# A change to a kernel

A Trainium2 kernel in Tile for eight cores. Each change is traced through the code before it is run; then its result is given, and at the end why.

## The inputs

From the reference program:

~~~python
D_MODEL = 1024
BATCH = 1
SEQ = 256
DEPTH = 2
D_CONV = D_MODEL
CONV_GROUPS = 8
SHORT_CONV_K = 3
D_RNN = D_MODEL
RNN_HEADS = 4
RNN_HEAD_DIM = D_RNN // RNN_HEADS
RNN_CONV_K = 4
LRU_C = 8.0
N_BRANCH = 2
D_FF = 2816
D_IN = 3 * D_CONV + 2 * D_RNN + N_BRANCH * D_MODEL
SPLITS = (D_CONV, 2 * D_CONV, 3 * D_CONV, 3 * D_CONV + D_RNN, 3 * D_CONV + 2 * D_RNN)
ALPHA = (2.0 * DEPTH) ** 0.25
BETA = (8.0 * DEPTH) ** -0.25
LN_EPS = 1e-5
kernel_name = "hybrid_shortconv_rglru_macaron_deepnorm"
_drawn_inputs = setup_float32
def setup_float32(seed: int = 0) -> dict:
    key = jax.random.key(0)
    ks = jax.random.split(key, 20)
    f32 = jnp.float32
    nrm = lambda k, shape, scale: jax.random.normal(k, shape, f32) * scale
    x = jax.random.normal(ks[0], (BATCH, SEQ, D_MODEL), f32)
    w_in = nrm(ks[1], (DEPTH, D_MODEL, D_IN), D_MODEL ** -0.5)
    b_merge = nrm(ks[2], (DEPTH, N_BRANCH * D_MODEL), 0.1)
    sc_w = nrm(ks[3], (DEPTH, SHORT_CONV_K, D_CONV), SHORT_CONV_K ** -0.5)
    rc_w = nrm(ks[4], (DEPTH, RNN_CONV_K, D_RNN), RNN_CONV_K ** -0.5)
    rc_b = nrm(ks[5], (DEPTH, D_RNN), 0.02)
    rg_w = nrm(ks[6], (DEPTH, 2, RNN_HEADS, RNN_HEAD_DIM, RNN_HEAD_DIM), RNN_HEAD_DIM ** -0.5)
    rg_b = nrm(ks[7], (DEPTH, 2, D_RNN), 0.1)
    u = jax.random.uniform(ks[8], (DEPTH, D_RNN), f32, 0.9, 0.999)
    s_a = u ** (1.0 / LRU_C)
    a_param = jnp.log(s_a) - jnp.log1p(-s_a)
    w_out_conv = nrm(ks[9], (DEPTH, D_CONV, D_MODEL), D_CONV ** -0.5)
    w_out_rnn = nrm(ks[10], (DEPTH, D_RNN, D_MODEL), D_RNN ** -0.5)
    w_o = nrm(ks[11], (DEPTH, D_MODEL, D_MODEL), BETA * D_MODEL ** -0.5)
    ffn_w1 = nrm(ks[12], (DEPTH, 2, D_MODEL, 2 * D_FF), D_MODEL ** -0.5)
    ffn_w2 = nrm(ks[13], (DEPTH, 2, D_FF, D_MODEL), BETA * D_FF ** -0.5)
    ln_g = 1.0 + nrm(ks[14], (DEPTH, 3, D_MODEL), 0.02)
    ln_b = nrm(ks[15], (DEPTH, 3, D_MODEL), 0.02)
    return {"x": x, "w_in": w_in, "b_merge": b_merge, "sc_w": sc_w, "rc_w": rc_w,
            "rc_b": rc_b, "rg_w": rg_w, "rg_b": rg_b, "a_param": a_param,
            "w_out_conv": w_out_conv, "w_out_rnn": w_out_rnn, "w_o": w_o,
            "ffn_w1": ffn_w1, "ffn_w2": ffn_w2, "ln_g": ln_g, "ln_b": ln_b}
def setup_float32(seed=0):
    import zlib
    import numpy as np
    out = dict(_drawn_inputs(seed))
    spreads = {}
    factors = {'b_merge': 5.035, 'rc_b': 3.927, 'rg_b': 8.0}
    for name, (base, spread) in spreads.items():
        noise = np.random.default_rng([zlib.crc32(name.encode()), seed]).standard_normal(out[name].shape)
        drawn = base * np.exp(spread * noise) if base else spread * noise
        out[name] = __import__('jax').numpy.asarray(drawn.astype(out[name].dtype))
    for name, factor in factors.items():
        out[name] = (out[name] * factor).astype(out[name].dtype)
    return out
def setup_inputs():
    return {k: jnp.asarray(v).astype(jnp.bfloat16) for k, v in setup_float32(0).items()}
~~~

## The kernel

This version passes the check below.

~~~python
import random
from concourse import mybir, bass
from concourse.masks import make_identity
BF = mybir.dt.bfloat16
F32 = mybir.dt.float32
I32 = mybir.dt.int32
ALU = mybir.AluOpType
AF = mybir.ActivationFunctionType
ALL = ("core_a", "core_b", "hbm")
PAIR = ("core_a", "core_b")
G8 = [list(range(8))]
D = 1024
DFF = 2816
FS = DFF // 8
ALPHA = 4.0 ** 0.25
EPS = 1e-5
ALPHA_HI = 1.4140625
MAGIC = float(0x5F3759DF)
C0, C1, C2 = 1.87661283, -1.25212918, 0.37551654
MM = 62
LV = 127
LEAD = 1700
TRIES = 0
class Null:
    def __getattr__(self, name):
        return self
    def __call__(self, *a, **k):
        return Null()
    def __getitem__(self, i):
        return self
    def __setitem__(self, i, v):
        pass
    def __enter__(self):
        return self
    def __exit__(self, *a):
        return False
    def __mul__(self, o):
        return self
    __add__ = __floordiv__ = __mod__ = __mul__
class Mark:
    def __init__(self, eng, fl):
        self.eng, self.fl = eng, fl
    def __getattr__(self, name):
        f = getattr(self.eng, name)
        def call(*a, **k):
            i = f(*a, **k)
            if self.fl.on:
                self.fl.marks.append((self.fl.end, i))
            return i
        return call
class Flow:
    def __init__(self, bias):
        self.bias = bias
        self.seen = []
        self.free = {}
        self.procs = []
        self.ev = {}
        self.n = 0
        self.cur = None
        self.fill = None
        self.on = False
        self.start = 0.0
        self.end = 0.0
        self.marks = []
        self.resv = {}
    def spawn(self, gen, vt=0.0, prio=0, h=None):
        self.n += 1
        c = self.cur
        name = (*c[7], c[8]) if c else (self.n,)
        if c:
            c[8] += 100
        p = [vt, prio, self.n, gen, None, h if h is not None else (c[5] if c else 0), 0.0, name, 0]
        self.procs.append(p)
        self._advance(p)
        self.cur = c
    def _advance(self, p):
        self.cur = p
        try:
            p[4] = next(p[3])
            p[8] += 1
            op = (p[7], p[8])
            self.seen.append(op)
            p[6] = self.bias.get(op, 0.0)
        except StopIteration:
            self.procs.remove(p)
    def fire(self, name, delay=0.0):
        self.ev[name] = self.cur[0] + delay
    def run(self):
        while self.procs:
            best = None
            for p in self.procs:
                r = p[4]
                if r[0] == "wait":
                    if r[1] not in self.ev:
                        continue
                    start = max(p[0], self.ev[r[1]])
                else:
                    start = max(p[0], self.free.get(r[0], 0.0))
                    if r[0] == "DMA" and len(r) > 3:
                        for t in sorted(self.resv.values()):
                            if start + r[1] > t - r[3] and start < t + 700:
                                start = t + 730
                key = (start + p[6], p[1], p[5], p[0], p[2])
                if best is None or key < best[0]:
                    best = (key, start, p)
            assert best is not None, [p[4] for p in self.procs]
            _, start, p = best
            r = p[4]
            if r[0] == "wait":
                p[0] = start
            else:
                eng, dur = r[0], r[1]
                self.start = start
                late = 0
                if eng == "PE" and self.fill:
                    late = self.fill(self.free.get("PE", 0.0), start, dur)
                    dur += late
                self.free[eng] = self.end = start + dur
                p[0] = start + (r[2] + late if len(r) > 2 else dur + 200)
            self._advance(p)
def input_shard_spec():
    return {
        "sc_w": (None, None, ALL),
        "rc_w": (None, None, PAIR),
        "rc_b": (None, PAIR),
        "rg_w": (None, None, PAIR, None, "hbm"),
        "rg_b": (None, None, ALL),
        "a_param": (None, ALL),
        "w_out_conv": (None, None, ALL),
        "w_out_rnn": (None, None, ALL),
        "w_o": (None, ALL, None),
        "ffn_w2": (None, None, ALL, None),
    }
def kernel(tc, ins, outs):
    body(tc, ins, outs[0], Flow(order()), True)
def timed(bias):
    fl = Flow(bias)
    try:
        body(Null(), Null(), Null(), fl, False)
    except AssertionError:
        return 1e9, fl.seen
    return max(fl.free.values()), fl.seen
def order():
    rng = random.Random(1)
    best = {}
    t, seen = timed(best)
    for _ in range(TRIES):
        bias = dict(best)
        for _ in range(rng.choice((1, 1, 2, 4))):
            op = rng.choice(seen)
            if op in bias and rng.random() < 0.5:
                del bias[op]
            else:
                bias[op] = rng.uniform(-350.0, 700.0)
        u, now = timed(bias)
        if u <= t:
            t, best, seen = u, bias, now
    return best
def body(tc, ins, out, fl, real):
    nc = tc.nc
    ds = bass.ds if real else Null()
    pid = nc.sync.partition_id()
    vpid = nc.vector.partition_id()
    gpid = nc.gpsimd.partition_id()
    V, S, P, T = Mark(nc.vector, fl), Mark(nc.scalar, fl), nc.gpsimd, Mark(nc.tensor, fl)
    Sync = mybir.DependencyInfo(mybir.DependencyClass.Sync, mybir.DependencyReason.DATA)
    E = mybir.EngineType
    with tc.sbuf_pool(name="w", bufs=1) as wp, tc.sbuf_pool(name="act", bufs=2) as ap, tc.psum_pool(
        name="ps", bufs=7
    ) as pp, tc.psum_pool(name="warm", bufs=1) as warmp, tc.manual_schedule(engines={E.PE, E.Activation, E.DVE, E.Pool, E.SP}):
        def bank(shape, dt=F32):
            return pp.tile(shape, dt, name="ps", tag="ps")
        wz = wp.tile([128, 512], BF, name="wz")
        V.memset(wz[:], 0.0)
        wps = warmp.tile([128, 512], F32, name="wps")
        cols = []
        def cold(t):
            n = 0
            for at, c in reversed(cols):
                if at <= t - 5100:
                    break
                if at < t - 1700:
                    n += c
            return n < 2900
        def recent(t):
            n = 0
            for at, c in reversed(cols):
                if at <= t - 3400:
                    break
                n += c
            return n
        def keep_warm(free, start, dur):
            t = free
            while t + (430 if cold(t) else 260) < start - 350:
                if recent(t) < 4200:
                    nc.tensor.matmul(wps[:], wz[:, 0:128], wz[:], start=True, stop=True)
                    cols.append((t, 512))
                t += 430 if cold(t) else 260
            cols.append((start + dur / 2, dur / MM * 128))
            return dur * 0.65 if cold(start) else 0
        mm = T.matmul
        def bias(dst, i):
            mm(dst, brow[:, i, :], one[:], start=True, stop=False)
        W1 = {(l, s): wp.tile([128, 2, 8, FS], BF, name=f"w1_{l}{s}") for l in (0, 1) for s in (0, 1)}
        xtok = [W1[1, 1][:, h].rearrange("p k c -> p (k c)")[:, 0:D] for h in (0, 1)]
        xin = ins["x"][0].rearrange("(h p) f -> p h f", p=128)
        nc.sync.dma_start(out=xtok[0], in_=xin[:, 0])
        apar = wp.tile([2, 128], BF, name="apar")
        nc.scalar.dma_start(out=apar[:], in_=ins["a_param"][:, :])
        nc.scalar.dma_start(out=xtok[1], in_=xin[:, 1])
        ident = wp.tile([128, 128], BF, name="ident")
        if real:
            make_identity(nc, ident[:])
        ones = wp.tile([128, 128], BF, name="ones")
        V.memset(ones[:], 1.0 / D)
        al = wp.tile([128, 2, 128], BF, name="al")
        ahi = ALPHA_HI
        V.tensor_scalar(al[:, 0], ident[:], ahi, None, ALU.mult)
        V.tensor_scalar(al[:, 1], ident[:], ALPHA - ahi, None, ALU.mult)
        prm1 = wp.tile([96, 128], BF, name="prm1")
        prm2 = wp.tile([36, 128], BF, name="prm2")
        P.memset(prm2[:], 0.0)
        nc.gpsimd.dma_start(out=prm1[0:48], in_=ins["ln_g"].rearrange("l i (t p) -> (l i t) p", p=128))
        nc.gpsimd.dma_start(out=prm1[48:96], in_=ins["ln_b"].rearrange("l i (t p) -> (l i t) p", p=128))
        nc.gpsimd.dma_start(out=prm2[0:16], in_=ins["rc_w"].rearrange("l i (t p) -> (l i t) p", p=128))
        nc.gpsimd.dma_start(out=prm2[20:26], in_=ins["sc_w"].rearrange("l i p -> (l i) p"))
        brow = wp.tile([128, 4, 128], BF, name="brow")
        P.memset(brow[:], 0.0)
        nc.gpsimd.dma_start(out=brow[0:1], in_=ins["rc_b"].rearrange("l (t p) -> (l t) p", p=128).unsqueeze(0))
        nc.gpsimd.dma_start(out=prm2[28:32], in_=ins["rg_b"].rearrange("l g p -> (l g) p"))
        nc.gpsimd.dma_start(
            out=prm2[32:36],
            in_=ins["b_merge"].rearrange("l (g c) -> (l g) c", g=2)[:, ds(gpid * 128, 128)],
        )
        one = wp.tile([128, 128], BF, name="one")
        V.memset(one[:], 1.0)
        W2, WIN, RG, WOC, WOR, WO = {}, {}, {}, {}, {}, {}
        for l in (0, 1):
            for s in (0, 1):
                W2[l, s] = wp.tile([128, 3, D], BF, name=f"w2_{l}{s}")
                V.memset(W2[l, s][0:32, 2, :], 0.0)
        def load(dur, name, dst, src):
            yield "DMA", dur, dur, 1 if fl.start < 30000 else 500
            i = nc.sync.dma_start(out=dst, in_=src)
            best = None
            for m in reversed(fl.marks):
                if fl.start > 9000 and m[0] <= fl.start - LEAD and (best is None or m[0] > best[0]):
                    best = m
            if best is not None:
                tc.add_manual_dep(i.ins, best[1].ins.name, Sync, reason="pace")
            if name is not None:
                fl.fire(name, 1000)
        def load_ffn(l, s):
            src = ins["ffn_w1"][l, s].rearrange("(k p) c -> p k c", p=128)
            n = 4 if (l, s) == (0, 0) else 2
            for gu in (0, 1):
                for k in range(0, 8, n):
                    yield from load(
                        275 * n,
                        ("w1", l, s, gu, k // 4 * 4) if (k + n) % 4 == 0 else None,
                        W1[l, s][:, gu, k : k + n, :],
                        src[:, k : k + n, ds(pid * FS + gu * DFF, FS)],
                    )
            src2 = ins["ffn_w2"][l, s]
            for k in (0, 1):
                yield from load(790, None, W2[l, s][:, k, :], src2[k * 128 : k * 128 + 128])
            yield from load(600, ("w2", l, s), W2[l, s][32:128, 2, :], src2[256:352])
        def load_mix(l):
            src = ins["w_in"][l].rearrange("(k p) c -> p k c", p=128)
            seg = {}
            WIN[l] = seg
            xr = wp.tile([128, 8, 256], BF, name=f"wxr{l}")
            seg["xe"], seg["xo"] = xr[:, :, 0:128], xr[:, :, 128:256]
            for k in (0, 4):
                yield from load(
                    800,
                    ("xe", l) if k else None,
                    xr[:, k : k + 4, :],
                    src[:, k : k + 4, ds((pid // 2) * 256 + 3 * D, 256)],
                )
            fl.fire(("xo", l), 1000)
            RG[l] = wp.tile([128, 2, 2, 128], BF, name=f"rg{l}")
            for g in (0, 1):
                yield from load(
                    370, ("rg", l) if g else None, RG[l][:, g], ins["rg_w"][l, g, 0].rearrange("(k p) c -> p k c", p=128)
                )
            for n, o in (("c", D), ("v", 2 * D), ("b", 0), ("y", 4 * D), ("ga", 5 * D), ("gb", 6 * D)):
                t = wp.tile([128, 8, 128], BF, name=f"w{n}{l}")
                seg[n] = t[:]
                for k in (0, 4):
                    yield from load(
                        730,
                        (n, l) if k else None,
                        t[:, k : k + 4, :],
                        src[:, k : k + 4, ds(pid * 128 + o, 128)],
                    )
            WOC[l] = wp.tile([128, 8, 128], BF, name=f"woc{l}")
            src = ins["w_out_conv"][l].rearrange("(k p) c -> p k c", p=128)
            for k in (0, 4):
                yield from load(730, ("woc", l) if k else None, WOC[l][:, k : k + 4], src[:, k : k + 4])
            WOR[l] = wp.tile([128, 8, 128], BF, name=f"wor{l}")
            src = ins["w_out_rnn"][l].rearrange("(k p) c -> p k c", p=128)
            for k in (0, 4):
                yield from load(730, ("wor", l) if k else None, WOR[l][:, k : k + 4], src[:, k : k + 4])
            WO[l] = wp.tile([128, D], BF, name=f"wo{l}")
            yield from load(760, ("wo", l), WO[l][:], ins["w_o"][l])
        def loader():
            yield from load_ffn(0, 0)
            yield from load_mix(0)
            yield from load_ffn(0, 1)
            yield from load_ffn(1, 0)
            yield from load_mix(1)
            yield from load_ffn(1, 1)
        A2A, AGX, UA, UB = {}, {}, {}, {}
        for h in (0, 1):
            UA[h] = wp.tile([128, 8, 128], BF, name=f"ua{h}")
            UB[h] = wp.tile([128, 8, 128], BF, name=f"ub{h}")
            for s in (0, 1, 2):
                for g in (0, 1):
                    A2A[s, h, g] = wp.tile([128, 8, 64], BF, name=f"a2a{s}{h}{g}")
                    AGX[s, h, g] = wp.tile([128, 8, 64], BF, name=f"agx{s}{h}{g}")
        shared = [t[:] for d in (A2A, AGX, UA, UB) for t in d.values()]
        sp = wp.tile([128, 2], F32, name="sp")
        tw = wp.tile([128, 1], F32, name="tw")
        cp4 = wp.tile([128, 2], F32, name="cp4")
        X, XHL = {}, {}
        GEN = {0: 0, 1: 0}
        lnp = wp.tile([128, 2, 2, 3, 8], F32, name="lnp")
        chp = wp.tile([128, 36], F32, name="chp")
        hb = wp.tile([128, 8], F32, name="hb")
        DSC = {l: wp.tile([128, 3, 128], BF, name=f"dsc{l}") for l in (0, 1)}
        DRC = {l: wp.tile([128, 2, 4, 128], BF, name=f"drc{l}") for l in (0, 1)}
        CV = {l: wp.tile([128, 2 + 256], BF, name=f"cv{l}") for l in (0, 1)}
        XB = {l: wp.tile([128, 2, 3 + 256], BF, name=f"xb{l}") for l in (0, 1)}
        for l in (0, 1):
            V.memset(CV[l][:, 0:2], 0.0)
            V.memset(XB[l][:, :, 0:3], 0.0)
        def start(h):
            yield "PE", 500, 800
            pt = bank([128, 8, 128], BF)
            for f in range(8):
                T.transpose(pt[:, f, :], xtok[h][:, f * 128 : (f + 1) * 128], ident[:])
            if h:
                pap = bank([128, 2], BF)
                T.transpose(pap[:], apar[:], ident[0:2, 0:2])
                S.activation(sp[:], pap[:], AF.Softplus, scale=-1.0)
                S.activation(tw[:], sp[:, 0:1], AF.Tanh)
                P.tensor_scalar(cp4[:], sp[:], 4.0, None, ALU.mult)
            X[h] = []
            for g in (0, 1):
                yield "V", 330, 330
                xg = ap.tile([128, 8, 64], BF, name=f"x0_{h}{g}", tag="as", bufs=6)
                V.tensor_copy(
                    xg[:].rearrange("p r (f j) -> p f r j", j=16),
                    pt[:, g * 4 : g * 4 + 4, :].rearrange("p f (r j) -> p f r j", j=16),
                )
                X[h].append(xg)
                fl.fire(("x", h, 0, g), 200)
            fl.spawn(start_res(h), fl.cur[0])
            yield from half(h)
        def start_res(h):
            yield "V", 200
            xa = ap.tile([128, 128], BF, name="xb", tag="xb", bufs=4)
            for g in (0, 1):
                V.tensor_copy(
                    xa[:, g * 64 : g * 64 + 64], X[h][g][:, ds(vpid, 1), :].rearrange("p a f -> p (a f)")
                )
            XHL[h] = (xa[:], None)
        def params():
            yield "PE", 250, 500
            pt = bank([128, 128], BF)
            T.transpose(pt[:, 0:36], prm2[:], ident[0:36, 0:36])
            pt1 = bank([128, 128], BF)
            T.transpose(pt1[:, 0:96], prm1[:], ident[0:96, 0:96])
            yield "V", 350
            V.tensor_copy(chp[:], pt[:, 0:36])
            V.tensor_scalar(hb[:], chp[:, 28:36], 0.5, None, ALU.mult)
            V.tensor_copy(lnp[:].rearrange("p a l i t -> p (a l i t)"), pt1[:, 0:96])
            fl.spawn(diags(), fl.cur[0])
        def diags():
            for l in (0, 1):
                if l:
                    yield "wait", ("ua", 0, 0)
                for t in (0, 1):
                    yield "POOL", 1300
                    w = chp[:, l * 8 + t : l * 8 + t + 7 : 2].unsqueeze(2).to_broadcast([128, 4, 128])
                    P.tensor_tensor(DRC[l][:, t], ident[:].unsqueeze(1).to_broadcast([128, 4, 128]), w, ALU.mult)
                if l == 0:
                    fl.fire("par")
                yield "POOL", 1000
                w = chp[:, 20 + l * 3 : 23 + l * 3].unsqueeze(2).to_broadcast([128, 3, 128])
                P.tensor_tensor(DSC[l][:], ident[:].unsqueeze(1).to_broadcast([128, 3, 128]), w, ALU.mult)
        cm = tc.collective(replica_groups=G8, shared_outs=shared, sems=56)
        cc = cm.__enter__()
        sem_i = [0]
        def xchg(dst, src, made, dur, **kw):
            yield "POOL", 100, 450
            fl.resv[id(dst)] = fl.cur[0]
            s = cc.sems[sem_i[0]]
            sem_i[0] += 1
            cc.remote_dma_broadcast_einops(dst[:], src, remote_sem=s, **kw)
            cc.wait_inc(s, 16, acquire=[dst[:]])
            yield "DMA", dur, dur + 400
            fl.resv.pop(id(dst))
        def a2a(dst, src, made):
            return xchg(dst, src, made, 365, rearrange="R p S f -> S p R f")
        def gather(dst, src, made, dur=365):
            return xchg(dst, src, made, dur, repeat="R p f -> S p R f")
        def expect(dst, delay):
            fl.resv[id(dst)] = fl.cur[0] + delay
        def rsqrt(v, y, t, p, dur):
            yield "V", dur, dur + LV
            V.tensor_scalar(y.bitcast(I32), v.bitcast(I32), -0.5, MAGIC, ALU.mult, ALU.add)
            yield "V", dur, dur + LV
            V.tensor_tensor(t, y, y, ALU.mult)
            yield "V", dur, dur + LV
            V.tensor_tensor(t, t, v, ALU.mult)
            yield "V", dur, dur + LV
            V.tensor_scalar(p, t, C2, C1, ALU.mult, ALU.add)
            yield "V", dur, dur + LV
            V.tensor_tensor(t, p, t, ALU.mult)
        def evac(dst, src, scale, eng):
            if eng == "ACT":
                return S.activation(dst, src, AF.Copy, scale=scale)
            return V.tensor_scalar(dst, src, scale, None, ALU.mult)
        def send(s, h, g, po, scale, done):
            expect(A2A[s, h, g], 1100)
            src = ap.tile([128, 8, 4, 16], BF, name="as", tag="as", bufs=6)
            e, dur = ("ACT", 480) if g else ("V", 600)
            yield e, dur
            made = evac(
                src[:].rearrange("p r f j -> p f r j"), po[:].rearrange("p f (r j) -> p f r j", j=16), scale, e
            )
            yield from a2a(A2A[s, h, g], src[:].rearrange("p r f j -> p r (f j)"), made)
            fl.fire(done)
        def spread(s, h, g, src, made, done):
            yield from gather(AGX[s, h, g], src, made)
            fl.fire(done)
        def reduce_ln(l, s, h):
            xh, xl = XHL[h]
            zz = ap.tile([128, 2, 128], BF, name="zz")
            z = ap.tile([128, 8, 16], F32, name="z")
            key = ("zz", l, s, h)
            def part(g):
                c = slice(g * 64, g * 64 + 64)
                sm = bank([128, 64])
                yield "PE", MM, MM
                first = (al[:, 0], xh), (al[:, 1], xh)
                if xl is not None:
                    first = (ident[:], xh), (ident[:], xl)
                for i in (0, 1):
                    mm(sm[:], first[i][0], first[i][1][:, c], start=(i == 0), stop=False)
                yield "wait", ("a2a", l, s, h, g)
                yield "PE", 8 * MM / 2, 8 * MM / 2 + 200
                for r in range(8):
                    mm(sm[:], ident[:], A2A[s, h, g][:, r, :], start=False, stop=(r == 7))
                yield "ACT", 105, 105
                S.activation(zz[:, 1, c], sm[:], AF.Square)
                yield "ACT", 105, 105
                S.copy(zz[:, 0, c], sm[:])
                fl.fire((*key, g), 200)
                yield "ACT", 105, 0
                S.copy(z[:].rearrange("p f j -> p (f j)")[:, c], sm[:])
            fl.spawn(part(0), fl.cur[0])
            fl.spawn(part(1), fl.cur[0])
            st = bank([128, 2, 16])
            for g in (0, 1):
                yield "wait", (*key, g)
                yield "PE", 4 * 25, 300 if g else 100
                for f in range(4 * g, 4 * g + 4):
                    mm(st[:], ones[:], zz[:, :, f * 16 : f * 16 + 16], start=(f == 0), stop=(f == 7))
            expect(AGX[s, h, 0], 2700)
            mu2 = ap.tile([128, 16], F32, name="mu2")
            yield "ACT", 64, 210
            S.activation(mu2[:], st[:, 0], AF.Square)
            v = ap.tile([128, 16], F32, name="v")
            yield "V", 85, 0
            V.scalar_tensor_tensor(v[:], st[:, 1], EPS, mu2[:], ALU.add, ALU.subtract)
            mu = ap.tile([128, 16], F32, name="mu")
            yield "V", 80, 210
            V.tensor_copy(mu[:], st[:, 0])
            g = lnp[:, 0, l, s, :].unsqueeze(2).to_broadcast([128, 8, 16])
            b = lnp[:, 1, l, s, :].unsqueeze(2).to_broadcast([128, 8, 16])
            zc = ap.tile([128, 8, 16], F32, name="zc")
            zg = ap.tile([128, 8, 16], F32, name="zg")
            yield "POOL", 870, 0
            P.tensor_tensor(zc[:], z[:], mu[:].unsqueeze(1).to_broadcast([128, 8, 16]), ALU.subtract)
            P.tensor_tensor(zg[:], zc[:], g, ALU.mult)
            zg_at = fl.free["POOL"] + 200
            y = ap.tile([128, 16], F32, name="y")
            t = ap.tile([128, 16], F32, name="t")
            pq = ap.tile([128, 16], F32, name="pq")
            yield from rsqrt(v[:], y[:], t[:], pq[:], 85)
            yield "V", 85, 85 + LV
            V.scalar_tensor_tensor(y[:], t[:], C0, y[:], ALU.add, ALU.mult)
            fl.cur[0] = max(fl.cur[0], zg_at)
            zn = ap.tile([128, 8, 16], F32, name="zn")
            xb = ap.tile([128, 8, 16], BF, name="xb", bufs=4)
            GEN[h] += 1
            for g in (0, 1):
                f = slice(g * 4, g * 4 + 4)
                yield "V", 135, 135
                V.tensor_tensor(zn[:, f], zg[:, f], y[:].unsqueeze(1).to_broadcast([128, 4, 16]), ALU.mult)
            for g in (0, 1):
                f = slice(g * 4, g * 4 + 4)
                yield "V", 135, 135
                made = V.tensor_tensor(xb[:, f], zn[:, f], b[:, f], ALU.add)
                fl.spawn(
                    spread(s, h, g, xb[:, f].rearrange("p f j -> p (f j)"), made, ("x", h, GEN[h], g)), fl.cur[0] + 200
                )
            fl.spawn(next_res(h, zn, b), fl.cur[0] + 200, 2)
            X[h] = [AGX[s, h, 0], AGX[s, h, 1]]
        def next_res(h, zn, b):
            xr = ap.tile([128, 8, 16], F32, name="xr")
            rh = ap.tile([128, 8, 16], BF, name="rh")
            rl = ap.tile([128, 8, 16], BF, name="rl")
            yield "POOL", 400, 400
            P.tensor_tensor(xr[:], zn[:], b, ALU.add)
            yield "POOL", 300, 300
            P.tensor_scalar(xr[:], xr[:], ALPHA, None, ALU.mult)
            yield "POOL", 300, 300
            P.tensor_copy(rh[:], xr[:])
            yield "POOL", 400, 400
            P.tensor_tensor(rl[:], xr[:], rh[:], ALU.subtract)
            XHL[h] = (rh[:].rearrange("p f j -> p (f j)"), rl[:].rearrange("p f j -> p (f j)"))
        def xk(x, k):
            return x[k // 4][:, :, k % 4 * 16 : k % 4 * 16 + 16]
        def mm8(dst, w, x, first=True):
            for k in range(8):
                i = mm(dst, w(k), xk(x, k), start=(first and k == 0), stop=(k == 7))
        def up(l, s, h, gu, ps, x):
            w1 = W1[l, s]
            fl.cur[1] = 1
            for kc in (0, 4):
                yield "wait", ("w1", l, s, gu, kc)
                yield "wait", ("x", h, GEN[h], kc // 4)
                for m, o in enumerate((0, 128, 224)):
                    yield "PE", 4 * MM, 4 * MM
                    for k in range(kc, kc + 4):
                        mm(
                            ps[:, m, :],
                            w1[:, gu, k, o : o + 128],
                            xk(x, k),
                            start=(k == 0 and m == 0),
                            stop=(k == 7 and m == 2),
                        )
            fl.cur[1] = 0
        def ffn(l, s, h, ls):
            x = X[h]
            w2 = W2[l, s]
            key = ("ffn", l, s, h)
            pg = bank([128, 3, 128])
            yield from up(l, s, h, 0, pg, x)
            sg = ap.tile([128, 3, 128], F32, name="sg")
            hh = ap.tile([128, 3, 128], BF, name="hh")
            def silu():
                th = sg
                yield "ACT", 371
                S.activation(th[:], pg[:], AF.Tanh, scale=0.5)
                yield "V", 469
                V.scalar_tensor_tensor(sg[:], th[:], 1.0, pg[:], ALU.add, ALU.mult)
                fl.fire(key + ("sg",))
            fl.spawn(silu(), fl.cur[0] + 250)
            pu = bank([128, 3, 128])
            yield from up(l, s, h, 1, pu, x)
            fl.spawn(gate_all(key, hh, sg, pu), fl.cur[0] + 250)
            po = [bank([128, 4, 128]), bank([128, 4, 128])]
            yield "wait", ("w2", l, s)
            expect(A2A[ls, h, 0], 2300)
            for g in (0, 1):
                for k in range(3):
                    yield "wait", key + (k,)
                    yield "PE", 4 * MM, 4 * MM
                    for f in range(4):
                        c = (g * 4 + f) * 128
                        mm(
                            po[g][:, f, :],
                            w2[:, k, c : c + 128],
                            hh[:, k, :],
                            start=(k == 0 and f == 0),
                            stop=(k == 2 and f == 3),
                        )
                fl.spawn(send(ls, h, g, po[g], 0.25, ("a2a", l, ls, h, g)), fl.cur[0] + 200)
            yield from reduce_ln(l, ls, h)
        def gate_all(key, hh, sg, pu):
            yield "wait", key + ("sg",)
            for m in range(3):
                yield "V", 200
                V.tensor_tensor(hh[:, m], sg[:, m], pu[:, m, :], ALU.mult)
                fl.fire(key + (m,))
        HLAST = {}
        def rnn(l, h):
            x = X[h]
            xb = XB[l]
            t0 = h * 128
            px = bank([128, 2, 128])
            fl.cur[1] = 1
            yield "wait", ("xe", l)
            for kc in (0, 4):
                yield "wait", ("x", h, GEN[h], kc // 4)
                for i, n in enumerate(("xe", "xo")):
                    yield "PE", 4 * MM, 4 * MM
                    for k in range(kc, kc + 4):
                        mm(
                            px[:, i, :],
                            WIN[l][n][:, k, :],
                            xk(x, k),
                            start=(i == 0 and k == 0),
                            stop=(i == 1 and k == 7),
                        )
            fl.cur[0] += 250
            fl.fire(("inproj", l, h))
            fl.cur[1] = 0
            yield "ACT", 260
            S.copy(xb[:, :, 3 + t0 : 131 + t0], px[:])
            if h == 0:
                fl.fire(("xb", l))
            else:
                yield "wait", ("xb", l)
            yield "wait", "par"
            pc = bank([128, 2, 128])
            yield "PE", 10 * MM, 10 * MM + 250
            for t in (0, 1):
                bias(pc[:, t, :], l * 2 + t)
                for i in range(4):
                    k = mm(pc[:, t, :], DRC[l][:, t, i, :], xb[:, t, t0 + i : t0 + i + 128], start=False, stop=(i == 3))
            xc = ap.tile([128, 2, 128], BF, name="xc")
            yield "ACT", 264
            S.copy(xc[:], pc[:])
            yield "wait", ("rg", l)
            pg = bank([128, 2, 128])
            yield "PE", 4 * MM, 4 * MM + 200
            for g in (1, 0):
                for k in (0, 1):
                    mm(pg[:, 1 - g, :], RG[l][:, g, k, :], xc[:, k, :], start=(k == 0), stop=(k == 1))
            th = ap.tile([128, 2, 128], F32, name="thg")
            for i in (0, 1):
                yield "ACT", 251, 0
                if i == 0:
                    thr_at = fl.cur[0] + 251 + 150
                c = l * 2 + 1 - i
                S.activation(th[:, i], pg[:, i, :], AF.Tanh, scale=0.5, bias=hb[:, c : c + 1])
            fl.cur[0] = thr_at
            thi = th[:, 1]
            arg = ap.tile([128, 128], F32, name="arg")
            yield "V", 256, 256 + 150
            V.tensor_scalar(arg[:], th[:, 0], cp4[:, l : l + 1], cp4[:, l : l + 1], ALU.mult, ALU.add)
            tl = ap.tile([128, 128], F32, name="tl")
            yield "ACT", 200, 200
            S.activation(tl[:], arg[:], AF.Tanh)
            e2 = ap.tile([128, 128], F32, name="e2")
            yield "ACT", 200, 200
            S.activation(e2[:], arg[:], AF.Exp, scale=-2.0)
            a = ap.tile([128, 128], F32, name="a")
            yield "ACT", 200, 0
            S.activation(a[:], arg[:], AF.Exp, scale=-1.0)
            fl.cur[0] += 200
            gi = ap.tile([128, 128], F32, name="gi")
            yield "V", 135, 0
            V.tensor_scalar(gi[:], thi, 0.5, 0.5, ALU.mult, ALU.add)
            m2 = ap.tile([128, 128], F32, name="m2")
            yield "V", 200, 200 + LV
            V.scalar_tensor_tensor(m2[:], e2[:], 1.0, tl[:], ALU.add, ALU.mult)
            if h == 0:
                V.memset(m2[:, 0:1], 1.0)
            vq = ap.tile([128, 128], F32, name="vq")
            y = ap.tile([128, 128], F32, name="ym")
            own = xc[:, ds(gpid % 2, 1), :].rearrange("p a f -> p (a f)")
            def gated():
                yield "POOL", 420, 420
                P.tensor_tensor(vq[:], m2[:], own, ALU.mult)
                yield "POOL", 420, 420
                P.tensor_tensor(vq[:], vq[:], gi[:], ALU.mult)
                yield "wait", ("y0", l, h)
                yield "POOL", 420, 600
                P.tensor_tensor(vq[:], vq[:], y[:], ALU.mult)
                fl.fire(("q", l, h))
            t = ap.tile([128, 128], F32, name="tm")
            pq = ap.tile([128, 128], F32, name="pm")
            fl.spawn(gated(), fl.cur[0] + 80)
            r = rsqrt(m2[:], y[:], t[:], pq[:], 200)
            yield next(r)
            yield next(r)
            fl.fire(("y0", l, h), 80)
            yield from r
            bb = ap.tile([128, 128], F32, name="bb")
            yield "wait", ("q", l, h)
            yield "V", 200, 200 + LV
            V.scalar_tensor_tensor(bb[:], t[:], C0, vq[:], ALU.add, ALU.mult)
            hs = ap.tile([128, 128], F32, name="hs")
            if h:
                yield "wait", ("hs", l)
            yield "V", 320
            V.tensor_tensor_scan(hs[:], a[:], bb[:], 0.0 if h == 0 else HLAST[l][:, 127:128], ALU.mult, ALU.add)
            HLAST[l] = hs
            if h == 0:
                fl.fire(("hs", l))
            ub = ap.tile([128, 128], BF, name="ubs")
            yield "wait", ("gl", l, h)
            yield "V", 200
            made = V.scalar_tensor_tensor(ub[:], hs[:], 0.5, GL[h][:], ALU.mult, ALU.mult)
            yield from gather(UB[h], ub[:], made, 730)
            fl.fire(("ub", l, h))
        GL, TG = {}, {}
        def conv(l, h):
            x = X[h]
            cv = CV[l]
            t0 = h * 128
            yield "wait", ("inproj", l, h)
            fl.cur[0] -= 250
            pcv = bank([128, 4, 128])
            for i, n in enumerate(("c", "v", "b", "y")):
                yield "wait", (n, l)
                yield "PE", 8 * MM, 8 * MM
                mm8(pcv[:, i, :], lambda k: WIN[l][n][:, k, :], x)
            fl.spawn(conv2(l, h, pcv), fl.cur[0] + 250, 0)
            pga = bank([128, 2, 128])
            tgab = ap.tile([128, 2, 128], F32, name="tgab")
            for i, n in enumerate(("ga", "gb")):
                yield "wait", (n, l)
                yield "PE", 8 * MM, 8 * MM
                mm8(pga[:, i, :], lambda k: WIN[l][n][:, k, :], x)
            fl.cur[0] += 200
            for i in (0, 1):
                yield "ACT", 251, 251
                c = 4 + l * 2 + i
                S.activation(tgab[:, i], pga[:, i, :], AF.Tanh, scale=0.5, bias=hb[:, c : c + 1])
            TG[h] = tgab
            fl.fire(("tg", l, h))
        def conv2(l, h, pcv):
            cv = CV[l]
            t0 = h * 128
            csb = ap.tile([128, 2, 128], F32, name="csb")
            yield "ACT", 160
            S.copy(csb[:, 0], pcv[:, 0, :])
            yield "V", 200
            V.tensor_tensor(cv[:, 2 + t0 : 130 + t0], csb[:, 0], pcv[:, 1, :], ALU.mult)
            if h == 0:
                fl.fire(("cv", l))
            else:
                yield "wait", ("cv", l)
            yield "ACT", 160, 0
            S.copy(csb[:, 1], pcv[:, 2, :])
            pc = bank([128, 128])
            expect(UA[h], 1100)
            yield "PE", 3 * MM, 3 * MM + 250
            for i in range(3):
                k = mm(pc[:], DSC[l][:, i, :], cv[:, t0 + i : t0 + i + 128], start=(i == 0), stop=(i == 2))
            ua = ap.tile([128, 128], BF, name="uas")
            yield "V", 200
            made = V.tensor_tensor(ua[:], csb[:, 1], pc[:], ALU.mult)
            fl.spawn(send_ua(l, h, ua, made), fl.cur[0], 0)
            yb = pcv[:, 3, :]
            y2 = ap.tile([128, 128], F32, name="y2")
            yield "ACT", 200
            S.activation(y2[:], yb, AF.Square)
            yield "V", 200
            V.scalar_tensor_tensor(y2[:], y2[:], 1.0 / 0.044715, yb, ALU.add, ALU.mult)
            tg = ap.tile([128, 128], F32, name="tg")
            yield "ACT", 200
            S.activation(tg[:], y2[:], AF.Tanh, scale=0.7978845608028654 * 0.044715)
            gl = ap.tile([128, 128], F32, name="gl")
            yield "V", 200
            V.scalar_tensor_tensor(gl[:], tg[:], 1.0, yb, ALU.add, ALU.mult)
            GL[h] = gl
            fl.fire(("gl", l, h))
        def send_ua(l, h, ua, made):
            yield from gather(UA[h], ua[:], made, 730)
            fl.fire(("ua", l, h))
        def mixer(l, h):
            fl.spawn(conv(l, h), fl.cur[0], 2)
            me = fl.cur
            yield from rnn(l, h)
            py = bank([128, 2, 128])
            mmt = ap.tile([128, 2, 128], F32, name="mm")
            for i, (w, u, n, wn) in enumerate(((WOC[l], UA[h], "ua", "woc"), (WOR[l], UB[h], "ub", "wor"))):
                yield "wait", (n, l, h)
                yield "wait", (wn, l)
                yield "PE", 8 * MM, 8 * MM
                for r in range(8):
                    k = mm(py[:, i, :], w[:, r, :], u[:, r, :], start=(r == 0), stop=(r == 7))
            yield "wait", ("tg", l, h)
            fl.cur[0] += 250
            yield "V", 330
            V.scalar_tensor_tensor(mmt[:], TG[h][:], 1.0, py[:], ALU.add, ALU.mult)
            m = ap.tile([128, 128], BF, name="m")
            expect(A2A[1, h, 0], 1700)
            yield "V", 200
            V.tensor_tensor(m[:], mmt[:, 0], mmt[:, 1], ALU.add)
            yield "wait", ("wo", l)
            po = [bank([128, 4, 128]), bank([128, 4, 128])]
            for g in (0, 1):
                yield "PE", 4 * MM, 4 * MM
                for f in range(4):
                    c = (g * 4 + f) * 128
                    mm(po[g][:, f, :], WO[l][:, c : c + 128], m[:], start=True, stop=True)
                fl.spawn(send(1, h, g, po[g], 0.5, ("a2a", l, 1, h, g)), fl.cur[0] + 200)
            yield from reduce_ln(l, 1, h)
        def half(h):
            for l in (0, 1):
                yield from ffn(l, 0, h, 0)
                yield from mixer(l, h)
                yield from ffn(l, 1, h, 2)
            for k, e in ((0, "ACT"), (1, "V")):
                yield "wait", ("x", h, GEN[h], k)
                pt = bank([128, 4, 128], BF)
                xf = ap.tile([128, 4, 128], BF, name=f"xf{k}", tag="sg", bufs=2)
                yield "V", 200
                V.tensor_copy(
                    xf[:].rearrange("p f (r j) -> p f r j", j=16), X[h][k][:].rearrange("p r (f j) -> p f r j", j=16)
                )
                yield "PE", 4 * MM, 4 * MM
                for f in range(4):
                    T.transpose(pt[:, f, :], xf[:, f, :], ident[:])
                yield e, 480, 0
                ot = ap.tile([128, 512], BF, name="ot", tag="as", bufs=6)
                (S.copy if e == "ACT" else V.tensor_copy)(ot[:], pt[:].rearrange("p f t -> p (f t)"))
                (nc.sync if h == 0 or k else nc.scalar).dma_start(
                    out=out[0, h * 128 : h * 128 + 128, k * 512 : k * 512 + 512], in_=ot[:]
                )
        fl.fill = keep_warm
        fl.free["PE"] = 800.0
        fl.on = True
        fl.spawn(loader(), 3000.0, prio=1)
        fl.spawn(params(), 11200.0)
        for h in (0, 1):
            fl.spawn(start(h), 3050.0 + 900 * h, h=h)
        fl.run()
        cm.__exit__(None, None, None)
~~~

## The check

Each version is built for the chip and then run in the instruction-level simulator with its race detector on. The run must end, and the outputs must be finite and agree with the reference within bounds. A version can fail by a data race, a semaphore race, a deadlock, NaN or inf, wrong values, a read of memory that it has not written, or a refusal by the build. The simulator fills memory that was never written with NaN and refuses most reads of bytes that still belong to an earlier tile. Tile gives a tile its slot at its first write; tiles of one tag take their slots in the order in which the code first writes them, while other ready work may be reordered; a deadlock over slots is found when the kernel is built. The race detector takes semaphore waits and drains, with what follows from them, as order. Queue order serves between TensorE's matmuls and transposes, except in the row-tile case below; on another engine it does not order a compute instruction's write after an earlier compute instruction's read, whatever the distance. It also counts as data races, when nothing orders them, two engines on one PSUM bank and 32-partition quadrant, reads included; two matmuls from different row tiles of one tiling mode into one bank and quadrant; and two Pool instructions in which different Q7 cores both read or both write the same 16 partitions, the cores being counted from each operand's start partition. A wait on an engine's compute instruction covers its earlier compute instructions. Most reads of SBUF or PSUM bytes last written under another tensor's name are refused, padding included.

## Change 1, to the kernel above

~~~diff
--- before.py
+++ after.py
@@ -20,7 +20,7 @@
 MM = 62
 LV = 127
 LEAD = 1700
-TRIES = 0
+TRIES = 3000
 class Null:
     def __getattr__(self, name):
         return self
@@ -346,6 +346,7 @@
                 S.activation(sp[:], pap[:], AF.Softplus, scale=-1.0)
                 S.activation(tw[:], sp[:, 0:1], AF.Tanh)
                 P.tensor_scalar(cp4[:], sp[:], 4.0, None, ALU.mult)
+                fl.fire("cp4", 500)
             X[h] = []
             for g in (0, 1):
                 yield "V", 330, 330
@@ -366,6 +367,7 @@
                     xa[:, g * 64 : g * 64 + 64], X[h][g][:, ds(vpid, 1), :].rearrange("p a f -> p (a f)")
                 )
             XHL[h] = (xa[:], None)
+            fl.fire(("res", h, 0))
         def params():
             yield "PE", 250, 500
             pt = bank([128, 128], BF)
@@ -376,6 +378,7 @@
             V.tensor_copy(chp[:], pt[:, 0:36])
             V.tensor_scalar(hb[:], chp[:, 28:36], 0.5, None, ALU.mult)
             V.tensor_copy(lnp[:].rearrange("p a l i t -> p (a l i t)"), pt1[:, 0:96])
+            fl.fire("prm", 550)
             fl.spawn(diags(), fl.cur[0])
         def diags():
             for l in (0, 1):
@@ -437,12 +440,14 @@
             yield from gather(AGX[s, h, g], src, made)
             fl.fire(done)
         def reduce_ln(l, s, h):
-            xh, xl = XHL[h]
+            res = ("res", h, GEN[h])
             zz = ap.tile([128, 2, 128], BF, name="zz")
             z = ap.tile([128, 8, 16], F32, name="z")
             key = ("zz", l, s, h)
             def part(g):
                 c = slice(g * 64, g * 64 + 64)
+                yield "wait", res
+                xh, xl = XHL[h]
                 sm = bank([128, 64])
                 yield "PE", MM, MM
                 first = (al[:, 0], xh), (al[:, 1], xh)
@@ -461,6 +466,7 @@
                 fl.fire((*key, g), 200)
                 yield "ACT", 105, 0
                 S.copy(z[:].rearrange("p f j -> p (f j)")[:, c], sm[:])
+                fl.fire((*key, "z", g), 300)
             fl.spawn(part(0), fl.cur[0])
             fl.spawn(part(1), fl.cur[0])
             st = bank([128, 2, 16])
@@ -483,6 +489,9 @@
             b = lnp[:, 1, l, s, :].unsqueeze(2).to_broadcast([128, 8, 16])
             zc = ap.tile([128, 8, 16], F32, name="zc")
             zg = ap.tile([128, 8, 16], F32, name="zg")
+            for i in (0, 1):
+                yield "wait", (*key, "z", i)
+            yield "wait", "prm"
             yield "POOL", 870, 0
             P.tensor_tensor(zc[:], z[:], mu[:].unsqueeze(1).to_broadcast([128, 8, 16]), ALU.subtract)
             P.tensor_tensor(zg[:], zc[:], g, ALU.mult)
@@ -508,9 +517,9 @@
                 fl.spawn(
                     spread(s, h, g, xb[:, f].rearrange("p f j -> p (f j)"), made, ("x", h, GEN[h], g)), fl.cur[0] + 200
                 )
-            fl.spawn(next_res(h, zn, b), fl.cur[0] + 200, 2)
+            fl.spawn(next_res(h, GEN[h], zn, b), fl.cur[0] + 200, 2)
             X[h] = [AGX[s, h, 0], AGX[s, h, 1]]
-        def next_res(h, zn, b):
+        def next_res(h, gen, zn, b):
             xr = ap.tile([128, 8, 16], F32, name="xr")
             rh = ap.tile([128, 8, 16], BF, name="rh")
             rl = ap.tile([128, 8, 16], BF, name="rl")
@@ -523,6 +532,7 @@
             yield "POOL", 400, 400
             P.tensor_tensor(rl[:], xr[:], rh[:], ALU.subtract)
             XHL[h] = (rh[:].rearrange("p f j -> p (f j)"), rl[:].rearrange("p f j -> p (f j)"))
+            fl.fire(("res", h, gen))
         def xk(x, k):
             return x[k // 4][:, :, k % 4 * 16 : k % 4 * 16 + 16]
         def mm8(dst, w, x, first=True):
@@ -618,6 +628,7 @@
             else:
                 yield "wait", ("xb", l)
             yield "wait", "par"
+            yield "wait", "cp4"
             pc = bank([128, 2, 128])
             yield "PE", 10 * MM, 10 * MM + 250
             for t in (0, 1):
@@ -721,6 +732,7 @@
                 yield "PE", 8 * MM, 8 * MM
                 mm8(pga[:, i, :], lambda k: WIN[l][n][:, k, :], x)
             fl.cur[0] += 200
+            yield "wait", "prm"
             for i in (0, 1):
                 yield "ACT", 251, 251
                 c = 4 + l * 2 + i
@@ -773,12 +785,12 @@
             yield from rnn(l, h)
             py = bank([128, 2, 128])
             mmt = ap.tile([128, 2, 128], F32, name="mm")
-            for i, (w, u, n, wn) in enumerate(((WOC[l], UA[h], "ua", "woc"), (WOR[l], UB[h], "ub", "wor"))):
+            for i, (ws, us, n, wn) in enumerate(((WOC, UA, "ua", "woc"), (WOR, UB, "ub", "wor"))):
                 yield "wait", (n, l, h)
                 yield "wait", (wn, l)
                 yield "PE", 8 * MM, 8 * MM
                 for r in range(8):
-                    k = mm(py[:, i, :], w[:, r, :], u[:, r, :], start=(r == 0), stop=(r == 7))
+                    k = mm(py[:, i, :], ws[l][:, r, :], us[h][:, r, :], start=(r == 0), stop=(r == 7))
             yield "wait", ("tg", l, h)
             fl.cur[0] += 250
             yield "V", 330
~~~

### Trace

1. Hunks in order.
   - `TRIES = 3000`: `order()` now searches for per-step biases, changing emission order on all engines.
   - `start` fires "cp4"; `start_res` fires ("res", h, 0); `params` fires "prm". No memory is touched.
   - `reduce_ln`: reading `XHL[h]` moves into `part` behind ("res", h, GEN[h]). This concerns tags "xb", "rh", "rl" and the sm banks.
   - Both parts fire (key, "z", g); the Pool step waits for both and for "prm" (tiles z, lnp).
   - `next_res` takes `gen` and fires its "res" event.
   - `rnn` waits "cp4"; `conv` waits "prm" (hb).
   - `mixer` indexes WOC, WOR, UA and UB after its waits.

2. What an event is. `fire` stores a time in `self.ev`; `run` skips a process whose event is absent. These are Python generator events, not chip semaphores. They settle the order in which instructions are emitted, and Tile then derives the real semaphores from that order. The fault to look for is therefore a read emitted before its write, an exception, or a slot cycle.

3. The search itself. `timed` runs `body` with Null objects, and the kernel before the change already calls it once (`t, seen = timed(best)`), so Null covers the old lines. The new lines add mainly `fire`, `yield "wait"`, `ws[l]` and `us[h]`. `order` uses `random.Random(1)`, and nothing in the simulation depends on a core number, so all eight cores get one bias table and `sem_i` numbers semaphores alike. `fl.resv` is keyed by `id(dst)`, and the Null tiles stay alive in the dicts A2A, AGX, UA and UB, so keys stay distinct in both modes. The real pass replays the winning timeline.

4. Exceptions. `timed` catches only AssertionError. Could a bias produce a KeyError? The old tuple evaluated `WOC[l]` and `WOR[l]` before their waits; the new `ws[l]` comes after `yield "wait", (wn, l)`. `WIN[l][n]` follows (n, l), `RG[l]` follows ("rg", l), `WO[l]` follows ("wo", l), `HLAST[l]` follows ("hs", l), `GL[h]` follows ("gl", l, h) and `TG[h]` follows ("tg", l, h). `XHL[h]` now follows "res". None is left exposed.

5. Generations of the residual. First trip: GEN[h] is 0, `res` = ("res", h, 0), fired by `start_res` after XHL is set. Then `GEN[h] += 1` comes before `next_res(h, GEN[h], zn, b)`, and the next `reduce_ln` of that half evaluates ("res", h, 1). Sixth trip: it waits for 5, fired by the fifth `next_res`. Could a later generation overwrite XHL before the parts read it? The next `next_res` is spawned only after the zz events of those parts, which follow their residual matmuls. That closes.

6. Reads across processes under bias.
   - z: both parts fire "z" after `S.copy(z...)`, so zc cannot be emitted first.
   - lnp and hb: "prm" is fired after all three V copies. In `rnn`, "par" also comes from `diags`, which is spawned by `params`.
   - cp4: fired after the Pool multiply.
   - y in `gated`: `yield next(r)` twice emits the first rsqrt operation before "y0" fires, so y exists; vq, m2, gi and xc are emitted before the spawn.
   - CV and XB of half 1 wait for ("cv", l) and ("xb", l).

7. Unguarded reads: DSC[0], and DRC[1] with DSC[1]. "par" fires before the DSC[0] multiply, and `conv2` has no event for it. Can the search put the DSC matmul first? A bias lies in -350..700, and a step is chosen by start plus bias, so the relative shift of one pair is about 1050 ns. `params` starts at 11200; two Pool steps of 1300 and one of 1000 end near 16 µs alone, with a Pool step of 870 and some sends between. `conv2` of layer 0 needs the first FFN, two exchanges, a norm and the c, v, b, y weights, whose loads follow about 4.4 µs of w1, 2.2 µs of w2, 1.6 µs of xr and 0.7 µs of rg and then run 730 ns apiece. That puts the DSC read near 19 to 20 µs. The gap of some microseconds exceeds the shift. For layer 1, `diags` waits ("ua", 0, 0), while the read lies two FFNs later.

8. Remote buffers. Could another order let a peer overwrite AGX, A2A, UA or UB too early? AGX[0, h] of layer 1 can exist only after the peers' layer 0 sends, and A2A[1, h, g] depends on m, which depends on TG (the last ga and gb reads) and py. UA and UB are read by py before m. The ordering is by data, whatever the bias. 56 sends (48 for A2A and AGX, 8 for UA and UB) match `sems=56`.

9. Slots. Emission is a topological order of the data, so a cycle can arise only where a tag's live tiles exceed `bufs`. The PSUM tag has 7. In `ffn`, pg is read by silu and pu by the gates before po is finished, so a half holds about 2 to 4: po twice plus sm twice at the end. The new "res" wait makes sm start later, not sooner. A half in the mixer may hold pcv, pga, pc2, py and one RNN bank, 5. With 2 in the other half the sum is 7. `Flow` does not model banks, so the search could in principle emit an eighth write before a release; the shift of a microsecond makes this possible but not shown. SBUF tags with two slots ("rh", "zz", "sg") hold one tile per half, since each half runs in series.

10. Weighing. No read is placed before its write, no event is waited for without a firing process, and no exception is found. The riskiest new access is the residual read in `part`, closed by `fl.fire(("res", h, gen))`. The remaining exposure is a bank cycle caused by the searched order, only possible. A pass is forecast, with deadlock as the alternative.

Verdict before the run: it passes the check (chance of passing: 70 in 100).

### Result

The version passed the check.

## Why change 1 passed

A near version read memory that it had not written, or went out of bounds:

~~~text
concourse.bass_interp.WorkerFailure: Worker process crashed during simulation: 1 (exit code 1), 2 (exit code 1), 3 (exit code 1), 4 (exit code 1), 5 (exit code 1), 6 (exit code 1), 7 (exit code 1), 8 (exit code 1)
Worker 1 raised RuntimeError: Attempt to read data for sbuf tensor z_444 (id: 83) accessed memory that's partially uninitialized
(The other workers' errors are in this exception's `raised`, and on stderr.)
~~~

From that version to this one:

~~~diff
--- before.py
+++ after.py
@@ -347,4 +347,5 @@
                 S.activation(tw[:], sp[:, 0:1], AF.Tanh)
                 P.tensor_scalar(cp4[:], sp[:], 4.0, None, ALU.mult)
+                fl.fire("cp4", 500)
             X[h] = []
             for g in (0, 1):
@@ -378,4 +379,5 @@
             V.tensor_scalar(hb[:], chp[:, 28:36], 0.5, None, ALU.mult)
             V.tensor_copy(lnp[:].rearrange("p a l i t -> p (a l i t)"), pt1[:, 0:96])
+            fl.fire("prm", 550)
             fl.spawn(diags(), fl.cur[0])
         def diags():
@@ -465,4 +467,5 @@
                 yield "ACT", 105, 0
                 S.copy(z[:].rearrange("p f j -> p (f j)")[:, c], sm[:])
+                fl.fire((*key, "z", g), 300)
             fl.spawn(part(0), fl.cur[0])
             fl.spawn(part(1), fl.cur[0])
@@ -487,4 +490,7 @@
             zc = ap.tile([128, 8, 16], F32, name="zc")
             zg = ap.tile([128, 8, 16], F32, name="zg")
+            for i in (0, 1):
+                yield "wait", (*key, "z", i)
+            yield "wait", "prm"
             yield "POOL", 870, 0
             P.tensor_tensor(zc[:], z[:], mu[:].unsqueeze(1).to_broadcast([128, 8, 16]), ALU.subtract)
@@ -623,4 +629,5 @@
                 yield "wait", ("xb", l)
             yield "wait", "par"
+            yield "wait", "cp4"
             pc = bank([128, 2, 128])
             yield "PE", 10 * MM, 10 * MM + 250
@@ -726,4 +733,5 @@
                 mm8(pga[:, i, :], lambda k: WIN[l][n][:, k, :], x)
             fl.cur[0] += 200
+            yield "wait", "prm"
             for i in (0, 1):
                 yield "ACT", 251, 251
~~~

The place most likely to break is the Pool step in `reduce_ln`. `P.tensor_tensor(zc[:], z[:], ...)` reads a tile that another process, `part(g)`, writes last, after `fl.fire((*key, g), 200)`. That event releases only the statistics.

With `TRIES = 0` no bias exists, and the model's plain timing emits both `S.copy(z...` lines before the Pool step. With `TRIES = 3000` a bias may move the copy or the Pool step. A read emitted before its write gets no dependency on it, because Tile derives dependencies from what has been written so far. This rule follows from the code and the language's behaviour.

Here `fl.fire((*key, "z", g), 300)` follows each copy, and `yield "wait", (*key, "z", i)` for both halves precedes the Pool step, so every searched order emits the copies first. Waits on "prm" and "cp4" do the same for `lnp`, `hb` and `cp4`.

The near version lacks those lines. Its run stopped with sbuf tensor `z_444` "partially uninitialized". The message names the tensor, not the reader; in the code the `zc` subtraction is the only reader of `z`, so it was emitted with a column half's copy missing.

On a chip. No chip run of this version is shown, and a pass in the simulator leaves that open.

The trace in hindsight. The forecast was right. Step 6 decided it: it closes `z`, `lnp`, `hb` and `cp4` with their new events. Step 10 named the residual read as riskiest; the near run failed at `z`. Step 6 is false in one detail: `vq` is not emitted before the spawn, since `gated` itself writes it first, with its first multiply; only `m2`, `gi` and `xc` are emitted earlier.

Step 9 is false in "A half in the mixer may hold pcv, pga, pc2, py and one RNN bank, 5". `py` is first written after `rnn` returns and after the wait on ("ua", l, h). By then `pc` has been read, the "gl" wait has passed and the RNN banks are finished, so the count is 4. "With 2 in the other half" also takes the low end of that step's own 2 to 4.

Step 7 rested on estimated times. The pass settles the bank and DSC doubts for the order found with this seed only.

To carry over. When a search may reorder the emission of instructions in a Tile kernel, check for each tile shared between processes that each read comes behind an event fired after the write of what it reads, or behind a spawn made after that write; an order that came from modelled timing no longer protects it.
